# A change to a kernel

A Trainium2 kernel in raw Bass. Each change is traced through the code before it is run; then its result is given, and at the end why.

## The inputs

From the reference program:

~~~python
D_MODEL = 1024
BATCH = 1
SEQ = 256
DEPTH = 2
N_MIXERS = 2
N_MLSTM_LAYERS = (DEPTH + N_MIXERS - 1) // N_MIXERS
N_ATTN_LAYERS = DEPTH // N_MIXERS
MLSTM_HEADS = 4
MLSTM_QK_DIM = D_MODEL // (2 * MLSTM_HEADS)
MLSTM_V_DIM = D_MODEL // MLSTM_HEADS
MLSTM_CHUNK = 128
MLSTM_N_GATES = 4 * MLSTM_HEADS
MLSTM_IN_WIDTH = 2 * MLSTM_HEADS * MLSTM_QK_DIM + 2 * D_MODEL + MLSTM_N_GATES
FGATE_BIAS_LO = 3.0
FGATE_BIAS_HI = 6.0
ATTN_HEAD_DIM = 64
ATTN_Q_HEADS = D_MODEL // ATTN_HEAD_DIM
ATTN_KV_HEADS = 4
ATTN_GROUP = ATTN_Q_HEADS // ATTN_KV_HEADS
WINDOW = 128
ATTN_BLOCK = 128
ATTN_IN_WIDTH = (ATTN_Q_HEADS + 2 * ATTN_KV_HEADS) * ATTN_HEAD_DIM
ROPE_THETA = 10000.0
D_FF = -(-(8 * D_MODEL) // (3 * 256)) * 256
EPS = 1e-6
DEPTH_2 = 1
N_META = 16
BLOCK_Q = 128
RMS_EPS = 1e-6
MLA_HEADS = 16
MLA_Q_RANK = 256
MLA_KV_RANK = 128
MLA_NOPE_DIM = 64
MLA_ROPE_DIM = 32
MLA_V_DIM = 64
MLA_WIDTH = MLA_HEADS * MLA_V_DIM
FOX_HEADS = 16
FOX_HEAD_DIM = 64
def setup_inputs(seed=0):
    out = dict(first_inputs(seed))
    for name, value in second_inputs(seed + 1).items():
        if name != "x":
            out[name + "_2"] = value
    return out
def setup_inputs(seed=0):
    import zlib
    import numpy as np
    out = dict(_drawn_inputs(seed))
    spreads = {}
    factors = {'mlstm_norm_w': 3.129, 'attn_sink': 40.634, 'norm_ffn_w': 3.12}
    for name, (base, spread) in spreads.items():
        noise = np.random.default_rng([zlib.crc32(name.encode()), seed]).standard_normal(out[name].shape)
        drawn = base * np.exp(spread * noise) if base else spread * noise
        out[name] = __import__('jax').numpy.asarray(drawn.astype(out[name].dtype))
    for name, factor in factors.items():
        out[name] = (out[name] * factor).astype(out[name].dtype)
    return out
~~~

## The kernel

This version passes the check below. Parts that the changes do not touch are left out, as marked.

~~~python
from contextlib import ExitStack
import numpy as np
import concourse.bass as bass
from concourse import mybir
from concourse.alu_op_type import AluOpType as ALU
F32 = mybir.dt.float32
F32R = mybir.dt.float32r
I32 = mybir.dt.int32
ACT = mybir.ActivationFunctionType
AX = mybir.AxisListType.X
P = 128
R = 2
S = P * R
M = 16
L = M + S
D = 1024
KT = D // P
# ... lines 18 to 23 left out
NH = 16
FB = 11
TWO_PI = 2.0 * np.pi
C_MQ, C_MK, C_MV, C_MO, C_MOUT = 0, 1, 2, 4, 6
C_FFN = (8, 24)
C_AKV, C_AQ, C_AOUT = 19, 20, 22
C_C0, C_FK, C_FQ, C_FV, C_ZM, C_GA, C_BRM, C_ZF, C_GB, C_BRF, C_OUT = 35, 36, 38, 40, 42, 43, 46, 48, 49, 52, 54
N_CHUNKS = 56
STRIDE = {"zm": 2, "ga": 2, "zf": 3, "gb": 1}
U_GATES, U_DOWN, U_K, U_V, U_Q = 0, (1, 23), 45, 46, 47
# ... lines 34 to 36 left out
for _name, _n in (("norm_mix0", 8), ("norm_mix1", 8), ("norm_ffn0", 8), ("norm_ffn1", 8), ("mlstm_norm", 8),
                  ("pre_norm", 8), ("norm_final", 8), ("q_norm", 2), ("kv_norm", 1), ("b_gate", 4), ("fox_b", 1), ("inv_freq", 1),
# ... lines 39 to 41 left out
N_PC = _at
L0_CONST = 2 * P + H0 * P
L1_CONST = R * S
# ... lines 45 to 50 stand in the diff
RIDERS += [[("fq", 2 * n), ("fq", 2 * n + 1)] for n in range(4)]
RIDERS += token_major("fv", ts=(0, 1, 2)) + token_major("zm", (0,)) + token_major("ga", (0,))
RIDERS += token_major("zm", (1,)) + token_major("ga", (1,)) + token_major("brm") + token_major("zf", (0,)) + token_major("gb") + token_major("zf", (1,))
# ... lines 54 to 78 left out
USE = acc_plan()
# ... lines 80 to 82 left out
ST_TILES = {"x0": 8, "m_out": 8, "f0": 8, "x1": 8, "a_out": 8, "f1": 8, "u": 8, "cqkv": 3, "o_mla": 8, "o_fox": 8, "mixed": 8}
# ... lines 84 to 101 left out
ST = {}
_at = 0
for _name, _n in ST_TILES.items():
    ST[_name] = _at
# ... lines 106 to 108 left out
def two_blocks(nc, w_main, w_side, params, rows, c_l0, c_l1, c_b2, ident_d, x_d, meta_d, pos_d, out_d):
    ctx = ExitStack()
    with ctx:
# ... lines 112 to 115 left out
        bank = [ctx.enter_context(nc.psum_tensor(f"bank{i}", [P, 512], F32)) for i in range(8)]
# ... lines 117 to 127 left out
        x_hi = sb("x_hi", [P, KT, L], F32R)
        x_lo = sb("x_lo", [P, KT, L], F32R)
# ... lines 130 to 133 left out
        stat = sb("stat", [P, 32])
        small = sb("small", [P, 42])
        ffn_nat = sb("ffn_nat", [P, 2, R, 256])
        zero_r = g_hi[:, 512:512 + P]
        arena = sb("arena", [P, 17232])
        def ar(off, *shape):
            n = int(np.prod(shape))
            v = arena[:, off:off + n]
            names = "abcd"[:len(shape)]
            if len(shape) == 1:
                return v
            return v.rearrange(f"p ({' '.join(names)}) -> p {' '.join(names)}", **dict(zip(names[1:], shape[1:])))
        def pcol(name, k=0, n=1):
            return par[:, PC[name] + k:PC[name] + k + n]
# ... lines 148 to 151 left out
        cst_h = g_hi[:, :].rearrange("p (k t) -> p k t", k=3)
        cst_l = g_lo[:, :].rearrange("p (k t) -> p k t", k=3)
        XN = ar(4224, R, D)
# ... lines 155 to 171 left out
        cosT, sinT, a_o = ar(14720, S), ar(14976, S), ar(6272, R, D)
        a_sw, a_tmp, ang = ar(8320, 2, S), ar(8832, 2, S), ar(9344, 3, S)
        pos_i = ar(11648, S).bitcast(I32)
        a_sm, a_pt = ar(10112, 2, R, S), ar(11136, 4, P)
        fkT, fqT, f_v, f_vm = ar(0, 8, L), ar(2176, 8, S), s_raw[:, :, :], ar(6272, D)
        kT, v_m, v_mm = ar(7296, NH, L), ar(11648, R, D), ar(13696, D)
        o_fox, y_mix = ar(7296, R, D), ar(9344, R, D)
# ... lines 179 to 189 stand in the diff
        ncum = ffn_flat[0:NH, 512:512 + L]
        cum_hl, cum_sel = g_hi[:, 0:L], g_lo[:, 0:NH]
        r_row = ffn_nat[:, :, :, :].rearrange("p a r n -> p (a r n)")[:, 0:L]
        z_t = ffn_nat[:, :, :, :].rearrange("p a r n -> p a (r n)")
        row_g = ar(6272, D)
# ... lines 195 to 200 left out
        tp_ready, st_hi_ok, st_lo_ok = sem("tp_ready"), sem("st_hi_ok"), sem("st_lo_ok")
        xn_ready = sem("xn_ready")
        h_ready, h_half = sem("h_ready"), sem("h_half")
# ... lines 204 to 206 left out
        hg_ok = sem("hg_ok")
        rs_ok, rb_ps = sem("rs_ok"), sem("rb_ps")
        ss_ok = sem("ss_ok")
        in_landed, meta_landed, c0_landed, c1_landed, c2_landed = (
            sem("in_landed"), sem("meta_landed"), sem("c0_landed"), sem("c1_landed"), sem("c2_landed"))
# ... lines 212 to 227 left out
        k_ok, vz_ok, cum_ok = sem("k_ok"), sem("vz_ok"), sem("cum_ok")
        f_ps, f1_ok, f2_ok, ncum_ok, kpe_ps, kp_ok, kr_ps = (
            sem(n) for n in ("f_ps", "f1_ok", "f2_ok", "ncum_ok", "kpe_ps", "kp_ok", "kr_ps"))
# ... lines 231 to 233 left out
        def _(sp):
# ... lines 235 to 256 left out
            def ffn(layer):
                c0, u0 = C_FFN[layer] + 2, U_DOWN[layer] + 2
# ... lines 259 to 276 left out
            for i, (r, part) in enumerate(OUT_PARTS):
                sp.wait_ge(z_ok, Z_GATED + i + 1)
                sp.dma_start(out_rows[:, r, part], XN[:, r, part]).then_inc(out_landed, 16)
            sp.wait_ge(out_landed, 16 * len(OUT_PARTS))
        @block.gpsimd
        def _(pool):
# ... lines 283 to 290 left out
            for hh in range(H0):
# ... lines 292 to 305 left out
                pool.tensor_scalar(og, og, 1.0, None, ALU.add).then_inc(og1_ok, 1)
            pool.wait_ge(h_ready, 1)
            pool.dma_start(hm[0:M, :], meta_d).then_inc(meta_landed, 16)
            pool.dma_start(a_mask, c_l1.rearrange("p (r s) -> p r s", r=R)).then_inc(c1_landed, 16)
            pool.dma_start(pos_i[:, :], pos_d.to_broadcast([P, S])).then_inc(pos_landed, 16)
            pool.wait_ge(h_ready, 3)
# ... lines 312 to 320 stand in the diff
        def _(pe):
            def mm3(out, ah, al, bh, bl, first, last):
                pe.matmul(out, ah, bh, start=first, stop=False)
# ... lines 324 to 346 left out
            def part_b(c, key, b, t0, k0=0, k1=KT):
                bank_ = acc_wait(key) if k0 == 0 else acc[USE[key] % 2]
                for k in range(k0, k1):
                    if k % 4 == 0:
                        pe.wait_ge(w_lo_ok, 2 * c + k // 4 + 1)
                    ins = mm3(bank_[:, 0:L - t0], w_hi[:, c % 2, k, b * P:(b + 1) * P], w_lo[:, c % 2, k, b * P:(b + 1) * P],
                              x_hi[:, k, t0:L], x_lo[:, k, t0:L], k == 0, k == KT - 1)
                if k1 == KT:
                    done(ins, key)
# ... lines 356 to 358 left out
            def to_stationary(name, src, sem_, value, meta=None, ks=None):
                if sem_ is not None:
                    pe.wait_ge(sem_, value)
                for k in range(ST_TILES[name]) if ks is None else ks:
                    n = ST[name] + k
                    if n >= 2:
                        pe.wait_ge(st_lo_ok, n if tp_bank(n) is tp_bank(n - 1) else n - 1)
                    b = tp_bank(n)
                    if meta is not None:
                        pe.transpose(b[:, 0:M], meta(k), ident[0:M, 0:M])
                    for r in range(R):
                        ins = pe.transpose(b[:, M + r * P:M + (r + 1) * P], src(r, k), ident[:, :])
                    ins.then_inc(tp_ready, 1)
# ... lines 372 to 384 left out
            def st_wait(name, k=None):
                pe.wait_ge(st_lo_ok, ST[name] + (ST_TILES[name] if k is None else k + 1))
# ... lines 387 to 397 left out
            def rows_ready(value):
                return {0: lambda: pe.wait_ge(xn_ready, value)}
# ... lines 400 to 480 left out
            def ffn(layer, mixer):
                name, c0, u0 = f"ffn{layer}", C_FFN[layer], U_DOWN[layer]
                n0 = USE[(name, 0, 0)]
                def up(f, j, transposes):
                    slot = (c0 + j) % 2
                    for r in range(R):
                        b_ = (n0 + r) % 2
                        pe.wait_ge(acc_free[b_], (n0 + r) // 2 + f)
                        for k in range(KT):
                            if r == 0 and k % 4 == 0:
                                pe.wait_ge(w_lo_ok, 2 * (c0 + f) + k // 4 + 1)
# ... lines 492 to 505 left out
                def down(f, first=False, final=False):
                    pe.wait_ge(g_lo_ok, FB * layer + f + 1)
# ... lines 508 to 532 left out
                for k in range(KT):
# ... lines 534 to 536 left out
                    st_wait(f"f{layer}", k)
# ... lines 538 to 541 left out
                    if k % 4 == 0:
                        pe.wait_ge(w_lo_ok, 2 * c0 + k // 4 + 1)
# ... lines 544 to 557 left out
            streamed("x1", residual_rows, {0: lambda: pe.wait_ge(h_half, 1), 4: lambda: pe.wait_ge(h_ready, 2)},
                     [tiles_a(C_AKV, ("av", r), r, 256, 512) for r in range(R)])
            part_b(C_AKV, ("ak", 0), 0, M)
            pe.wait_ge(rs_ok, 2)
# ... lines 562 to 616 left out
            def tile_c0(i, t):
                return lambda k: part_a(C_C0, ("c0", i), t, k, k + 1, n1=KC0)
            pe.wait_ge(um_lo, 1)
            streamed("u", residual_rows, {0: lambda: pe.wait_ge(h_half, 2), 4: lambda: pe.wait_ge(h_ready, 4)},
                     [tile_c0(0, 2), tile_c0(1, 0)])
            part_a(C_C0, ("c0", 2), 1, 0, KT, n1=KC0)
            pe.wait_ge(ru_ok, 1)
# ... lines 624 to 631 stand in the diff
                ins = pe.transpose(bank[4][0:NH, a:a + n], cn[0:n, t, 448:464], ident[0:n, 0:n])
            ins.then_inc(f_ps, 1)
# ... lines 634 to 645 stand in the diff
                pe.wait_ge(s_lo_ok, U_K + 1)
                sl = U_K % 2
                done(mm3(b[:, 0:L], s_hi[:, sl, p * P:(p + 1) * P], s_lo[:, sl, p * P:(p + 1) * P],
                         cst_h[:, 2, :], cst_l[:, 2, :], True, True), ("uk", p))
# ... lines 650 to 737 left out
            pe.wait_ge(k_ok, 1)
# ... lines 739 to 791 left out
        def _(act):
            def split_main(c, slot):
                for g in range(2):
                    act.wait_ge(w_landed[g], 16 * c + 16)
                    act.activation(w_hi[:, slot, 4 * g:4 * g + 4, :], w_raw[:, g, :, :], ACT.Copy).then_inc(w_hi_ok, 1)
            def split_side(u, after=None):
                act.wait_ge(s_landed[u % 2], 16 * (u // 2 + 1))
                if after is not None:
                    act.wait_ge(acc_ready[USE[after] % 2], USE[after] // 2 + 1)
                act.activation(s_hi[:, u % 2, :], s_raw[:, u % 2, :], ACT.Copy).then_inc(s_hi_ok, 1)
# ... lines 802 to 805 left out
            def freed(ins, key):
                ins.then_inc(acc_free[USE[key] % 2], 1)
                if key in LAST and [key] not in RIDERS and LAST[key] + 2 < N_CHUNKS:
                    split_main(LAST[key] + 2, LAST[key] % 2)
# ... lines 810 to 812 left out
            def split_st(name, hi, scale=None, a=M, ks=None, after=None):
                for k in range(ST_TILES[name]) if ks is None else ks:
                    n = ST[name] + k
                    act.wait_ge(tp_ready, n + 1)
                    if after is not None and k == 0:
                        act.wait_ge(*after)
                    sc = 1.0 if scale is None else scale(k)
                    act.activation(hi(k), tp_bank(n)[:, a:L], ACT.Copy, scale=sc).then_inc(st_hi_ok, 1)
            def sums(name, src, after, value, scratch=XN):
                act.wait_ge(after, value)
                for r in range(R):
                    ins = act.activation(scratch[:, r, :], src[:, r, :], ACT.Square, accum_out=stat[:, r:r + 1])
                ins.then_inc(ss_ok, 1)
            def x_tile(t, a=M):
                return lambda k: t[:, k, a:L]
# ... lines 828 to 835 left out
            def split_half(c, slot, g):
                act.wait_ge(w_landed[g], 16 * c + 16)
                act.activation(w_hi[:, slot, 4 * g:4 * g + 4, :], w_raw[:, g, :, :], ACT.Copy).then_inc(w_hi_ok, 1)
# ... lines 839 to 858 left out
            for b in range(4):
                carry(mkT[:, b, :], ("mk", b), S)
                if b == 1:
# ... lines 862 to 864 left out
                    act.activation(row_b[0:H0, :, :], row_b[0:H0, :, :], ACT.Ln, bias=1.0).then_inc(fe_ok, 1)
            for c in range(2):
                for r in range(R):
                    if c == 0:
                        carry(v_aug[:, r, 0:2, 0:DV], ("mv", c, r))
                        act.wait_ge(kn_ps, r + 1)
                        act.activation(m_kn[:, r, :, :], bank[4][:, :].rearrange("p (a b) -> p a b", a=H0), ACT.Copy).then_inc(kn_ok, 1)
# ... lines 872 to 878 left out
            act.activation(mcol[:, 16:40], bank[5][:, 16:40], ACT.Exp).then_inc(mc_ok, 1)
            def squares(hh):
                act.wait_ge(n_done, 2 * hh + 2)
                for r in range(R):
                    ins = act.activation(m_sq[:, 4 * r + hh, :], XN[:, r, hh * DV:(hh + 1) * DV], ACT.Square,
                                         accum_out=stat[:, 4 * (hh // 2) + 2 * r + hh % 2:4 * (hh // 2) + 2 * r + hh % 2 + 1])
                if hh % 2:
                    ins.then_inc(ss_ok, 1)
            for hh in range(H0):
# ... lines 888 to 890 left out
                act.activation(m_ei[:, :, :], bank[2][:, 0:2 * P], ACT.Exp).then_inc(ei_ok, 1)
# ... lines 892 to 904 left out
                for d in range(2):
# ... lines 906 to 909 left out
                    act.activation(m_c[:, d, :], bank[5][:, 0:VW], ACT.Copy).then_inc(c_ok, 1)
                for r in range(R):
                    n = 4 * hh + 2 * r
                    act.wait_ge(rd_ok, 2 * hh + r + 1)
                    act.activation(XN[:, r, hh * DV:(hh + 1) * DV], n_bank[2 * r][:, 0:DV], ACT.Copy,
                                   scale=small[:, 2:3]).then_inc(hf_ok, 1)
# ... lines 916 to 918 left out
            def mixer_out(name, c, ffn_st, gain):
# ... lines 920 to 923 left out
                scale = lambda k: pcol(gain, k)
# ... lines 925 to 928 left out
            def ffn(layer, after):
                c0, u0, n0 = C_FFN[layer], U_DOWN[layer], USE[(f"ffn{layer}", 0, 0)]
                def gate(f):
                    for r in range(R):
                        act.wait_ge(acc_ready[(n0 + r) % 2], (n0 + r) // 2 + f + 1)
                        act.activation(ffn_nat[:, 0, r, :], acc[(n0 + r) % 2][:, 0:256], ACT.Silu,
                                       scale=stat[:, 24 + r:25 + r]).then_inc(silu_ok, 1)
                def turned(f):
                    act.wait_ge(g_tp, FB * layer + f + 1)
                    act.activation(ffh, bank[2][:, :], ACT.Copy).then_inc(g_hi_ok, 1)
                def block_(f, j, last=False):
                    turned(f - 1)
# ... lines 941 to 946 stand in the diff
                        act.wait_ge(s_landed[slot], 16 * (f + (u0 + s) // 2 + 1))
                        act.activation(s_hi[:, slot, :], s_raw[:, slot, :], ACT.Copy).then_inc(s_hi_ok, 1)
                act.wait_ge(rs_ok, 1 + 2 * layer)
                gate(0)
                split_main(c0 + 2, c0 % 2)
                with act.Fori(0, (FB - 1) // 2 - 1) as i:
                    block_(2 * i + 1, 1)
                    block_(2 * i + 2, 2)
                if layer == 0:
                    act.wait_ge(ang_ok, 1)
                    act.activation(sinT, ang[:, 0, :], ACT.Sin)
                    act.activation(cosT, ang[:, 1, :], ACT.Sin).then_inc(tab_ok, 1)
# ... lines 959 to 971 stand in the diff
                if i >= 2:
                    act.wait_ge(rot_ok, i - 1)
                for q in range(4):
                    ins = act.activation(a_sw[32 * (q ^ 1):32 * (q ^ 1) + 32, i % 2, :], b[32 * q:32 * q + 32, 0:S], ACT.Copy)
                ins.then_inc(sw_ok, 1)
                if key in LAST:
                    split_main(LAST[key] + 2, LAST[key] % 2)
# ... lines 979 to 988 left out
            act.activation(um[0:M, :], hm[0:M, :], ACT.Square, accum_out=stat[0:M, 0:1]).then_inc(ss_ok, 1)
# ... lines 990 to 993 left out
            def exps(n, tiles, s0, sink=None):
                act.wait_ge(nm_ok, n + 1)
                for r in range(R):
                    ins = act.activation(tiles(r), tiles(r), ACT.Exp, bias=small[:, s0 + 2 + r:s0 + 3 + r],
                                         accum_out=small[:, s0 + 4 + r:s0 + 5 + r])
# ... lines 999 to 1001 left out
            for n in range(-1, NH):
# ... lines 1003 to 1005 left out
                if n == 3:
                    act.wait_ge(um_g, 1)
                    act.activation(x_hi[:, :, 0:M], m_tmp, ACT.Copy).then_inc(um_hi, 1)
# ... lines 1009 to 1013 left out
                if n >= 0:
                    act.wait_ge(pt_ps, n + 1)
                    if n:
                        act.wait_ge(o_ps, n)
                    act.activation(a_pt[:, :, :], bank[5][:, :].rearrange("p (a b) -> p a b", a=4), ACT.Copy).then_inc(pt_ok, 1)
# ... lines 1019 to 1071 stand in the diff
                    i = ZN[key]
                    if i >= 2:
                        act.wait_ge(z_ok, z_count(i - 2))
                    act.activation(z_t[:, i % 2, :], b[:, :], ACT.Tanh,
                                   scale=half_u[:, key[2]:key[2] + 1]).then_inc(th_ok, 1)
                    if key in LAST and [key] not in RIDERS and LAST[key] + 2 < N_CHUNKS:
                        split_main(LAST[key] + 2, LAST[key] % 2)
                    return
                out = y_mix if key[0] == "ga" else XN
                freed(act.activation(out[:, key[2], key[1] * CH:(key[1] + 1) * CH], b[:, :], ACT.Tanh,
                                     scale=half_u[:, key[2]:key[2] + 1]), key)
# ... lines 1083 to 1085 left out
            def rider(key):
# ... lines 1087 to 1090 left out
                elif kind == "fv":
# ... lines 1092 to 1094 left out
                    if key[2] == 0:
                        act.wait_ge(vz_ok, 2)
# ... lines 1097 to 1108 left out
            def meta_turned(n):
                act.wait_ge(pt_ps, n + 1)
                act.wait_ge(o_ps, n)
                act.activation(pt[:, 384:640], bank[6][:, 0:2 * P], ACT.Copy).then_inc(ptm_ok, 1)
# ... lines 1113 to 1116 left out
            for n in range(2 * NH):
# ... lines 1118 to 1123 left out
                if n in MLA_TURNS:
                    split_st("o_mla", lambda k: y_hi[:, k, :], ks=MLA_TURNS[n])
                if n in FOX_TURNS:
                    split_st("o_fox", lambda k: y_hi[:, k, :], ks=FOX_TURNS[n])
                if keys:
                    rider(keys[-1])
# ... lines 1130 to 1135 stand in the diff
            split_st("o_fox", lambda k: y_hi[:, k, :], ks=(6, 7))
            for i, key in enumerate(TAIL_KEYS):
                if i == len(TAIL_KEYS) - 1:
                    split_st("mixed", x_tile(x_hi), lambda k: 0.5, ks=(0, 1))
                rider(key)
            acc_in(TAIL_KEYS[-1])
            split_both("mixed", lambda k: 0.5, C_OUT + 1, (C_OUT + 1) % 2, first=2)
            for c in range(2):
                for r in range(R):
# ... lines 1145 to 1147 left out
                    ins = act.activation(out_sq, o_fox[:, r, half], ACT.Square,
                                         accum_out=stat[:, 2 + 2 * r + c:3 + 2 * r + c])
                    if c == 1:
                        ins.then_inc(ss_ok, 1)
        @block.vector
        def _(dve):
            def rest_main(c, slot):
                for g in range(2):
                    dve.wait_ge(w_hi_ok, 2 * c + g + 1)
                    dve.tensor_tensor(w_lo[:, slot, 4 * g:4 * g + 4, :], w_raw[:, g, :, :],
                                      w_hi[:, slot, 4 * g:4 * g + 4, :], ALU.subtract).then_inc(w_lo_ok, 1)
            def rest_side(u):
                dve.wait_ge(s_hi_ok, u + 1)
                dve.tensor_tensor(s_lo[:, u % 2, :], s_raw[:, u % 2, :], s_hi[:, u % 2, :], ALU.subtract).then_inc(s_lo_ok, 1)
# ... lines 1162 to 1168 left out
            def rest_st(name, hi, lo, scale=None, a=M, ks=None):
                for k in range(ST_TILES[name]) if ks is None else ks:
                    n = ST[name] + k
                    dve.wait_ge(st_hi_ok, n + 1)
                    src = tp_bank(n)[:, a:L]
                    if scale is None:
                        ins = dve.tensor_tensor(lo(k), src, hi(k), ALU.subtract)
                    else:
                        ins = dve.scalar_tensor_tensor(out=lo(k), in0=src, scalar=scale(k), in1=hi(k),
                                                       op0=ALU.mult, op1=ALU.subtract)
                    ins.then_inc(st_lo_ok, 1)
            def rstd(name, parts, rows=P, first=0):
                i, n = RMS[name], sum(w for w, _ in parts)
                dve.wait_ge(ss_ok, i + 1)
                at = 0
                for w, width in parts:
                    dve.tensor_scalar(stat[0:rows, 8 + at:8 + at + w], stat[0:rows, first + at:first + at + w], 1.0 / width, EPS, ALU.mult, ALU.add)
                    at += w
                x, y, t = stat[0:rows, 8:8 + n], stat[0:rows, 16:16 + n], stat[0:rows, first:first + n]
                dve.drain()
                dve.tensor_scalar(y.bitcast(I32), x.bitcast(I32), -0.5, float(0x5F3759DF), ALU.mult, ALU.add)
                dve.tensor_scalar(x, x, -0.5, None, ALU.mult)
                for step in range(3):
                    dve.drain()
                    dve.tensor_tensor(t, y, y, ALU.mult)
                    dve.drain()
                    dve.tensor_tensor(t, t, x, ALU.mult)
                    dve.drain()
                    dve.scalar_tensor_tensor(out=y if step < 2 else stat[0:rows, 24:24 + n], in0=t, scalar=1.5, in1=y,
                                             op0=ALU.add, op1=ALU.mult)
                dve.drain()
            def root_col(k):
                return stat[:, 24 + k:25 + k]
            def x_tile(t, a=M):
                return lambda k: t[:, k, a:L]
            def rest_second(c, slot):
                dve.wait_ge(w_hi_ok, 2 * c + 2)
                dve.tensor_tensor(w_lo[:, slot, 4:8, :], w_raw[:, 1, :, :], w_hi[:, slot, 4:8, :], ALU.subtract).then_inc(w_lo_ok, 1)
# ... lines 1207 to 1220 left out
            def rest_half(c, slot, g):
                dve.wait_ge(w_hi_ok, 2 * c + g + 1)
                dve.tensor_tensor(w_lo[:, slot, 4 * g:4 * g + 4, :], w_raw[:, g, :, :],
                                  w_hi[:, slot, 4 * g:4 * g + 4, :], ALU.subtract).then_inc(w_lo_ok, 1)
            dve.wait_ge(in_landed, 48)
            rstd("x0", [(R, D)])
            scaled_rows(h).then_inc(xn_ready, 1)
# ... lines 1228 to 1285 left out
            def normed(pair):
# ... lines 1287 to 1295 left out
                ins.then_inc(xn_ready, 1)
            dve.wait_ge(c0_landed, 16)
            dve.wait_ge(mc_ok, 1)
            for hh in range(H0):
# ... lines 1300 to 1317 left out
                for r in range(R):
                    for d in range(2):
# ... lines 1320 to 1329 left out
                        if d == 0:
                            dve.reciprocal(small[:, 2:3], small[:, 1:2]).then_inc(rd_ok, 1)
                        else:
# ... lines 1333 to 1336 left out
                            dve.scalar_tensor_tensor(out=xs, in0=b[:, 0:DV], scalar=small[:, 3:4], in1=xs,
                                                     op0=ALU.mult, op1=ALU.add).then_inc(n_done, 1)
# ... lines 1339 to 1341 left out
            def mixer_out(name, ch, ffn_st, gain):
                for c in range(2):
                    for r in range(R):
# ... lines 1345 to 1347 left out
                        dve.tensor_tensor(hs, hs, b[:, :], ALU.add).then_inc(acc_free[USE[key] % 2], 1)
                        if (c, r) == (1, 1):
                            dve.drain().then_inc(h_ready, 1)
# ... lines 1351 to 1356 left out
                dve.drain().then_inc(rs_ok, 1)
# ... lines 1358 to 1384 left out
            def ffn(layer, after):
                c0, u0, n0 = C_FFN[layer], U_DOWN[layer], USE[(f"ffn{layer}", 0, 0)]
                def product(f):
                    for r in range(R):
                        b_ = (n0 + r) % 2
                        dve.wait_ge(silu_ok, 2 * FB * layer + 2 * f + r + 1)
                        dve.scalar_tensor_tensor(out=ffn_nat[:, 1, r, :], in0=acc[b_][:, 256:512], scalar=root_col(r),
                                                 in1=ffn_nat[:, 0, r, :], op0=ALU.mult, op1=ALU.mult).then_inc(acc_free[b_], 1)
                def turned(f):
                    dve.wait_ge(g_hi_ok, FB * layer + f + 1)
                    dve.tensor_tensor(ffl, bank[2][:, :].rearrange("p (k t) -> p k t", k=2), ffh,
                                      ALU.subtract).then_inc(g_lo_ok, 1)
                def block_(f, j, last=False):
                    turned(f - 1)
# ... lines 1399 to 1404 stand in the diff
                        dve.tensor_tensor(s_lo[:, slot, :], s_raw[:, slot, :], s_hi[:, slot, :],
                                          ALU.subtract).then_inc(s_lo_ok, 1)
                product(0)
                rest_main(c0 + 2, c0 % 2)
                if layer == 0:
                    angles()
                with dve.Fori(0, (FB - 1) // 2 - 1) as i:
                    block_(2 * i + 1, 1)
                    block_(2 * i + 2, 2)
# ... lines 1414 to 1419 stand in the diff
                        hs = h[:, r, cc * CH:(cc + 1) * CH]
                        ins = dve.tensor_tensor(hs, hs, bank[4 + 2 * r + cc][:, :], ALU.add)
# ... lines 1422 to 1431 stand in the diff
                dve.wait_ge(sw_ok, i + 1)
                dve.tensor_tensor(a_tmp[:, i % 2, :], acc[n % 2][:, 0:S], cosT, ALU.mult).then_inc(acc_free[n % 2], 1)
                dve.tensor_tensor(a_sw[:, i % 2, :], a_sw[:, i % 2, :], sinT, ALU.mult)
                dve.drain()
                dve.tensor_tensor(out, a_tmp[:, i % 2, :], a_sw[:, i % 2, :], ALU.add).then_inc(rot_ok, 1)
                after_key(key)
            def x1():
                rest_both("x1", lambda k: pcol("norm_mix1", k), C_AQ, C_AQ % 2, second=False)
                rstd("x1", [(R, D)])
                dve.drain().then_inc(rs_ok, 1)
# ... lines 1442 to 1457 left out
            dve.tensor_scalar(um[0:M, :], hm[0:M, :], stat[0:M, 24:25], None, ALU.mult).then_inc(um_ok, 1)
# ... lines 1459 to 1490 left out
            for n in range(-1, NH + 1):
# ... lines 1492 to 1497 left out
                if n == 3:
                    dve.wait_ge(um_ps, 1)
                    g = pcol("pre_norm", 0, KT)
                    dve.tensor_tensor(m_tmp, bank[6][:, 0:KT * M].rearrange("p (k t) -> p k t", k=KT),
                                      g.rearrange("p (k t) -> p k t", t=1).to_broadcast([P, KT, M]), ALU.mult).then_inc(um_g, 1)
                    dve.tensor_tensor(gain_u, g, pcol("norm_final", 0, KT), ALU.mult)
                    dve.wait_ge(um_hi, 1)
                    dve.tensor_tensor(x_lo[:, :, 0:M], m_tmp, x_hi[:, :, 0:M], ALU.subtract).then_inc(um_lo, 1)
                if n in AOUT_SPLITS:
                    rest_half(C_AOUT, C_AOUT % 2, AOUT_SPLITS.index(n))
# ... lines 1508 to 1510 left out
                    j = AQ_RIDERS.index(n)
                    rotated(6 + j, ("aq", 4 + j), aqT[:, 4 + j, :])
# ... lines 1513 to 1541 stand in the diff
            dve.drain()
            def keys_scaled(b):
                bk = acc_in(("fk", b))
                dve.tensor_tensor(fkT[:, b, :], bk[:, 0:L], r_row, ALU.mult).then_inc(acc_free[USE[("fk", b)] % 2], 1)
            def queries_scaled(b):
# ... lines 1547 to 1586 stand in the diff
                    dve.wait_ge(sc_ps, A2 + n - 1)
                dve.tensor_tensor(q_h[:, n % 2, :], b[:, 0:S], q_tab, ALU.mult).then_inc(acc_free[USE[("uq", n)] % 2], 1)
            def gate_rows():
                dve.tensor_copy(cum_hl[0:NH, :], ncum)
                dve.tensor_tensor(cum_sel, ident[:, 0:NH], ident[:, 64:64 + NH], ALU.add)
                dve.drain()
                dve.tensor_tensor(cum_hl[64:64 + NH, :], ncum, cum_hl[0:NH, :], ALU.subtract).then_inc(cum_ok, 1)
            def gate(key):
# ... lines 1595 to 1618 left out
                else:
                    dve.drain()
                    dve.tensor_tensor(y, y, g, ALU.add).then_inc(z_ok, 1)
# ... lines 1622 to 1625 left out
                       lambda r: b[:, 0:M + P] if r == 0 else b[:, M + P:416],
                       lambda r: c_mask[:, P:L] if r == 0 else c_mask)
            def head_out(n):
# ... lines 1629 to 1634 stand in the diff
                if n + 1 < 2 * NH:
# ... lines 1636 to 1641 stand in the diff
                if len(keys) == 2:
                    take[keys[0][0]](keys[0][1])
                if n:
                    head_out(n - 1)
                dve.wait_ge(pt_ps, A2 + n + 1)
                dve.tensor_copy(pt[:, 0:384], bank[5][:, 0:384]).then_inc(pt_ok, 1)
                if n in MLA_TURNS:
                    rest_st("o_mla", lambda k: y_hi[:, k, :], lambda k: y_lo[:, k, :], ks=MLA_TURNS[n])
# ... lines 1650 to 1653 left out
                elif keys:
                    gate(keys[-1])
                    after_key(keys[-1])
                for c, g in HALVES.get(n, ()):
# ... lines 1658 to 1663 stand in the diff
                out = o_fox[:, r, CH:D]
                dve.scalar_tensor_tensor(out=out, in0=z_t[:, r, :], scalar=half_u[:, r:r + 1], in1=out, op0=ALU.mult,
                                         op1=ALU.mult).then_inc(z_ok, 1)
            rest_half(C_BRF + 1, (C_BRF + 1) % 2, 0)
            rest_st("o_fox", lambda k: y_hi[:, k, :], lambda k: y_lo[:, k, :], ks=(4, 5))
            rest_half(C_BRF + 1, (C_BRF + 1) % 2, 1)
# ... lines 1670 to 1677 left out
            for c in range(2):
                half = slice(c * CH, (c + 1) * CH)
                for r in range(R):
# ... lines 1681 to 1685 left out
                    dve.wait_ge(ss_ok, RMS[f"post{r}"] + 1)
# ... lines 1687 to 1689 left out
                    for rr, part in OUT_PARTS:
                        if rr == r:
                            dve.scalar_tensor_tensor(out=XN[:, r, part], in0=XN[:, r, part], scalar=root_col(0),
                                                     in1=h[:, r, part], op0=ALU.mult, op1=ALU.add).then_inc(z_ok, 1)
def k_tiles(w):
    return w.reshape(-1, P, w.shape[1]).transpose(1, 0, 2)
def main_chunks(i):
# ... lines 1697 to 1719 left out
    cq, ckv, kpe, zm, fq, fk, fv, fl, zf, ga, gb = seg
# ... lines 1721 to 1765 left out
def constants():
# ... lines 1767 to 1778 left out
    k_tab = np.zeros((P, L))
# ... lines 1780 to 1804 left out
~~~

## The check

Each version is built for the chip and then run in the instruction-level simulator with its race detector on. The run must end, and the outputs must be finite and agree with the reference within bounds. A version can fail by a data race, a semaphore race, a deadlock, NaN or inf, wrong values, a read of memory that it has not written, or a refusal by the build. The simulator fills memory that was never written with NaN and refuses most reads of bytes that still belong to an earlier tile. The race detector takes semaphore waits and drains, with what follows from them, as order. Queue order serves between TensorE's matmuls and transposes, except in the row-tile case below; on another engine it does not order a compute instruction's write after an earlier compute instruction's read, whatever the distance. It also counts as data races, when nothing orders them, two engines on one PSUM bank and 32-partition quadrant, reads included; two matmuls from different row tiles of one tiling mode into one bank and quadrant; and two Pool instructions in which different Q7 cores both read or both write the same 16 partitions, the cores being counted from each operand's start partition. A wait on an engine's compute instruction covers its earlier compute instructions. Most reads of SBUF or PSUM bytes last written under another tensor's name are refused, padding included.

## Change 1, to the kernel above

~~~diff
--- before.py
+++ after.py
@@ -45,6 +45,8 @@
 B2_CONST = L + S + L + P
 KC0 = 464
 FK_EARLY = 4
+EARLY = (1,)
+LOGS_AT = 0
 def token_major(name, cs=(0, 1), ts=(0, 1)):
     return [[(name, c, t)] for c in cs for t in ts]
 RIDERS = [[("fk", b), ("fk", b + 1)] for b in range(FK_EARLY, 8, 2)]
@@ -179,11 +181,11 @@
         q_h, sm, pt = ar(14720, 2, S), ar(15232, 2, 416), ar(16064, 640)
         b2c, b2k = ar(16704, L + S), ar(15232, L + P)
         c_mask, q_tab, k_tab, k_sum = b2c[:, 0:L], b2c[:, L:], b2k[:, 0:L], b2k[:, L:]
-        cn, cqn = ar(7296, 3, KC0), ar(7296 + 3 * KC0, 3, 384)
+        cn, cqn = ar(11648, 3, KC0), ar(11648 + 3 * KC0, 3, 384)
         out_sq = ar(11648, CH)
         hm, um, m_tmp = ar(11904, D), ar(12928, D), ar(3328, KT, M)
-        sq = ar(11648, R, D)
-        gain_u, scale_u, half_u = pcol("norm_mix0", 0, KT), small[:, 32:34], small[:, 34:36]
+        sq = ar(9840, D)
+        gain_u, scale_u, half_u, fin_u = pcol("norm_mix0", 0, KT), small[:, 32:34], small[:, 34:36], small[:, 36:38]
         kp, f_row = ar(2560, L), ar(2832, 4, L)
         o_mla = XN
         ffn_flat = ffn_nat[:, :, :, :].rearrange("p a r n -> p (a r n)")
@@ -312,9 +314,10 @@
             pool.dma_start(b2c, c_b2[:, 0:L + S]).then_inc(c2_landed, 16)
             pool.dma_start(b2k, c_b2[:, L + S:]).then_inc(c2_landed, 16)
             pool.dma_start(row_g, rows[0]).then_inc(rowg_landed[0], 16)
-            pool.memset(v_mm, 0.0).then_inc(vz_ok, 1)
             pool.wait_ge(hg_ok, R)
             pool.memset(f_vm, 0.0).then_inc(vz_ok, 1)
+            pool.wait_ge(tp_ready, ST["cqkv"] + ST_TILES["cqkv"])
+            pool.memset(v_mm, 0.0).then_inc(vz_ok, 1)
             pool.wait_ge(o_ok, 3 * NH)
             pool.dma_start(row_g, rows[1]).then_inc(rowg_landed[1], 16)
         @block.tensor
@@ -624,8 +627,7 @@
             for r in range(R):
                 ins = pe.transpose(bank[6][:, r * P:(r + 1) * P], scale_u[:, r:r + 1].to_broadcast([P, P]), ident[:, :])
             ins.then_inc(ru_ps, 1)
-            for b in range(2):
-                part_b(C_FK, ("fk", b), b, 0)
+            part_b(C_FK, ("fk", 0), 0, 0)
             evacuated(("c0", 1), ("c0", 2))
             pe.wait_ge(c2_landed, 32)
             for t, a, n in ((0, 0, M), (1, M, P), (2, M + P, P)):
@@ -634,12 +636,17 @@
             for t, a, n in ((0, 0, M), (1, M, P), (2, M + P, P)):
                 ins = pe.transpose(bank[5][0:64, a:a + n], cn[0:n, t, 384:448], ident[0:n, 0:n])
             ins.then_inc(kpe_ps, 1)
-            for b in range(2, FK_EARLY):
-                part_b(C_FK, ("fk", b), b, 0)
-            to_stationary("cqkv", lambda r, k: cqn[:, 1 + r, k * P:(k + 1) * P], xn_ready, 4,
-                          meta=lambda k: cqn[0:M, 0, k * P:(k + 1) * P])
+            part_b(C_FK, ("fk", 1), 1, 0)
             pe.wait_ge(kp_ok, 1)
             pe.matmul(bank[6][:, 0:L], k_sum[0:64, :], kp[0:64, :], start=True, stop=True).then_inc(kr_ps, 1)
+            part_b(C_FK, ("fk", 2), 2, 0)
+            def cqkv_turn(*ks):
+                to_stationary("cqkv", lambda r, k: cqn[:, 1 + r, k * P:(k + 1) * P], xn_ready, 4,
+                              meta=lambda k: cqn[0:M, 0, k * P:(k + 1) * P], ks=ks)
+            cqkv_turn(0, 1)
+            part_b(C_FK, ("fk", 3), 3, 0, 0, KT // 2)
+            cqkv_turn(2)
+            part_b(C_FK, ("fk", 3), 3, 0, KT // 2, KT)
             st_wait("cqkv")
             for p in range(8):
                 b = acc_wait(("uk", p))
@@ -941,6 +948,8 @@
                     gate(f)
                     if not last:
                         split_main(c0 + f + 2, (c0 + j) % 2)
+                    elif layer in EARLY:
+                        split_half(c0 + FB + 1, c0 % 2, 0)
                     for s in range(2):
                         slot = (u0 + s) % 2
                         act.wait_ge(s_used, u0 + 2 * f + s - 2)
@@ -959,13 +968,13 @@
                 block_(FB - 2, 1)
                 block_(FB - 1, 2, last=True)
                 turned(FB - 1)
+                if layer in EARLY:
+                    split_half(c0 + FB + 1, c0 % 2, 1)
                 after()
-                if layer == 1:
-                    split_main(c0 + FB + 1, (c0 + 2) % 2)
-            def next_sides(layer):
+            def next_sides(layer, sides=(0, 1)):
                 u = U_DOWN[layer] + 2 * FB
                 act.wait_ge(s_used, u - 1)
-                for s in range(2):
+                for s in sides:
                     split_side(u + s)
             def swapped(i, key):
                 b = acc_in(key)
@@ -1019,53 +1028,62 @@
             split_both("a_out", None, C_AOUT + 1, (C_AOUT + 1) % 2)
             mixer_out("aout", C_AOUT, "f1", "norm_ffn1")
             def u_():
-                split_st("u", x_tile(x_hi), lambda k: gain_u[:, k:k + 1])
-                sums("fin", h, h_ready, 4, scratch=sq)
-                act.drain()
-                for r in range(R):
-                    act.wait_ge(hg_ok, r + 1)
-                    if r == 0:
-                        act.wait_ge(rs_ok, 4)
-                    ins = act.activation(sq[:, r, :], XN[:, r, :], ACT.Square, accum_out=stat[:, r:r + 1])
-                ins.then_inc(ss_ok, 1)
+                def square(row, col):
+                    act.drain()
+                    return act.activation(sq, row, ACT.Square, accum_out=stat[:, col:col + 1])
+                gains = lambda k: gain_u[:, k:k + 1]
+                split_st("u", x_tile(x_hi), gains, ks=range(4))
+                act.wait_ge(h_ready, 4)
+                square(h[:, 0, :], 0)
+                split_st("u", x_tile(x_hi), gains, ks=(4,))
+                square(h[:, 1, :], 1).then_inc(ss_ok, 1)
+                split_st("u", x_tile(x_hi), gains, ks=(5,))
+                next_sides(1, (0,))
+                split_st("u", x_tile(x_hi), gains, ks=(6,))
+                act.wait_ge(hg_ok, R)
+                square(XN[:, 0, :], 2)
+                split_st("u", x_tile(x_hi), gains, ks=(7,))
+                square(XN[:, 1, :], 3).then_inc(ss_ok, 1)
                 carry(cn[:, 0, :], ("c0", 0), KC0)
+                next_sides(1, (1,))
             ffn(1, u_)
             act.wait_ge(ru_ok, 1)
             for i in (1, 2):
                 carry(cn[:, i, :], ("c0", i), KC0, scale=scale_u[:, i - 1:i])
-                if i == 1:
-                    next_sides(1)
-            act.wait_ge(rs_ok, 5)
             act.drain()
             for i in range(3):
                 act.activation(cqn[:, i, 0:256], cn[:, i, 0:256], ACT.Square, accum_out=stat[:, i:i + 1])
                 ins = act.activation(cqn[:, i, 256:384], cn[:, i, 256:384], ACT.Square, accum_out=stat[:, 3 + i:4 + i])
             ins.then_inc(ss_ok, 1)
-            split_main(C_C0 + 2, C_C0 % 2)
+            act.activation(stat[:, 31:32], stat[:, 31:32], ACT.Exp, scale=0.0)
+            split_main(C_FK + 1, (C_FK + 1) % 2)
+            act.wait_ge(kr_ps, 1)
+            for a in range(0, NH, 4):
+                act.activation(kT[64:P, a:a + 4, :], bank[6][64:P, 0:L].rearrange("p (a l) -> p a l", a=1)
+                               .to_broadcast([64, 4, L]), ACT.Copy)
             split_st("cqkv", x_tile(cst_h, 0), lambda k: pcol("q_norm", k), a=0)
-            act.wait_ge(kr_ps, 1)
             for p in range(0, 8):
                 if USE[("uk", p)] % 2 == 0:
                     b = acc_in(("uk", p))
                     act.activation(kT[0:64, 2 * p, :], b[0:64, 0:L], ACT.Copy)
-                    freed(act.activation(kT[0:64, 2 * p + 1, :], b[64:P, 0:L], ACT.Copy), ("uk", p))
-                    a = 4 * (p // 2)
-                    ins = act.activation(kT[64:P, a:a + 4, :], bank[6][64:P, 0:L].rearrange("p (a l) -> p a l", a=1)
-                                         .to_broadcast([64, 4, L]), ACT.Copy)
-            ins.then_inc(k_ok, 1)
-            split_side(U_Q, after=("uk", 7))
-            act.wait_ge(f1_ok, 1)
-            act.activation(f_row[0:NH, 2, :], f_row[0:NH, 1, :], ACT.Exp, scale=-1.0)
-            act.drain()
-            act.activation(f_row[0:NH, 2, :], f_row[0:NH, 2, :], ACT.Ln, bias=1.0).then_inc(f2_ok, 1)
+                    ins = act.activation(kT[0:64, 2 * p + 1, :], b[64:P, 0:L], ACT.Copy)
+                    freed(ins, ("uk", p))
+            act.drain().then_inc(k_ok, 1)
             for i, t in enumerate((2, 0, 1)):
                 for cc in range(2):
                     if t == 2:
-                        act.wait_ge(vz_ok, 1)
+                        act.wait_ge(vz_ok, 2)
                         carry(v_mm[0:M, cc * CH:(cc + 1) * CH], ("uv", i, cc), rows=M)
                     else:
                         carry(v_m[:, t, cc * CH:(cc + 1) * CH], ("uv", i, cc))
+                if i == 0:
+                    split_side(U_Q, after=("uk", 7))
             split_side(U_Q + 1, after=("uv", 2, 1))
+            def forget_logs():
+                act.wait_ge(f1_ok, 1)
+                act.activation(f_row[0:NH, 2, :], f_row[0:NH, 1, :], ACT.Exp, scale=-1.0)
+                act.drain()
+                act.activation(f_row[0:NH, 2, :], f_row[0:NH, 2, :], ACT.Ln, bias=1.0).then_inc(f2_ok, 1)
             def gate_in(key):
                 b = acc_in(key)
                 if key in ZN:
@@ -1130,6 +1148,8 @@
                 turn_halves(n)
                 if n in (1, 5):
                     split_side(U_Q + 2 + n // 4, after=("uq", 3 + n // 4 * 4))
+                if n == LOGS_AT:
+                    forget_logs()
             split_half(C_BRF + 1, (C_BRF + 1) % 2, 0)
             split_st("o_fox", lambda k: y_hi[:, k, :], ks=(4, 5))
             split_half(C_BRF + 1, (C_BRF + 1) % 2, 1)
@@ -1399,6 +1419,8 @@
                     product(f)
                     if not last:
                         rest_main(c0 + f + 2, (c0 + j) % 2)
+                    elif layer in EARLY:
+                        rest_half(c0 + FB + 1, c0 % 2, 0)
                     for s in range(2):
                         slot = (u0 + s) % 2
                         dve.wait_ge(s_hi_ok, u0 + 2 * f + s + 1)
@@ -1414,6 +1436,8 @@
                 block_(FB - 2, 1)
                 block_(FB - 1, 2, last=True)
                 turned(FB - 1)
+                if layer in EARLY:
+                    rest_half(c0 + FB + 1, c0 % 2, 1)
                 for cc in range(2):
                     dve.wait_ge(s_used, u0 + 2 * FB - 2 + cc)
                     for r in range(R):
@@ -1422,10 +1446,8 @@
                     ins.then_inc(h_ready if cc else h_half, 1)
                 dve.drain()
                 after()
-                if layer == 1:
-                    rest_main(c0 + FB + 1, (c0 + 2) % 2)
-            def next_sides(layer):
-                for s in range(2):
+            def next_sides(layer, sides=(0, 1)):
+                for s in sides:
                     rest_side(U_DOWN[layer] + 2 * FB + s)
             def rotated(i, key, out):
                 n = USE[key]
@@ -1513,29 +1535,27 @@
             rest_both("a_out", None, C_AOUT + 1, (C_AOUT + 1) % 2)
             mixer_out("aout", C_AOUT, "f1", "norm_ffn1")
             def u_():
-                rest_st("u", x_tile(x_hi), x_tile(x_lo), lambda k: gain_u[:, k:k + 1], ks=range(4))
+                gains = lambda k: gain_u[:, k:k + 1]
+                rest_st("u", x_tile(x_hi), x_tile(x_lo), gains, ks=range(4))
                 dve.wait_ge(rowg_landed[0], 16)
                 for r in range(R):
                     dve.tensor_tensor(XN[:, r, :], h[:, r, :], row_g, ALU.mult).then_inc(hg_ok, 1)
-                    rest_st("u", x_tile(x_hi), x_tile(x_lo), lambda k: gain_u[:, k:k + 1], ks=range(4 + 2 * r, 6 + 2 * r))
+                    rest_st("u", x_tile(x_hi), x_tile(x_lo), gains, ks=(4 + r,))
+                next_sides(1, (0,))
+                rest_st("u", x_tile(x_hi), x_tile(x_lo), gains, ks=(6, 7))
                 rstd("fin", [(R, D)])
-                dve.tensor_copy(scale_u, stat[:, 24:26])
+                dve.tensor_copy(fin_u, stat[:, 24:26])
                 dve.tensor_tensor(half_u, stat[:, 24:26], stat[:, 24:26], ALU.mult)
-                dve.drain().then_inc(rs_ok, 1)
+                dve.drain()
                 dve.wait_ge(ss_ok, RMS["u"] + 1)
-                dve.tensor_tensor(stat[:, 0:R], stat[:, 0:R], half_u, ALU.mult)
-                dve.drain()
-                rstd("u", [(R, D)])
-                dve.tensor_copy(stat[:, 0:R], scale_u)
-                dve.drain()
-                dve.tensor_tensor(scale_u, scale_u, stat[:, 24:26], ALU.mult)
+                dve.tensor_tensor(stat[:, 2:4], stat[:, 2:4], half_u, ALU.mult)
+                dve.drain()
+                rstd("u", [(R, D)], first=2)
+                dve.tensor_tensor(scale_u, fin_u, stat[:, 24:26], ALU.mult)
                 dve.drain()
                 dve.tensor_scalar(half_u, scale_u, 0.5, None, ALU.mult).then_inc(ru_ok, 1)
+                next_sides(1, (1,))
             ffn(1, u_)
-            for r in range(R):
-                dve.tensor_scalar(h[:, r, :], XN[:, r, :], stat[:, r:r + 1], None, ALU.mult)
-            dve.drain().then_inc(rs_ok, 1)
-            next_sides(1)
             dve.memset(r_row[:, 0:M], 1.0)
             dve.wait_ge(ru_ps, 1)
             dve.tensor_copy(r_row[:, M:L], bank[6][:, 0:S])
@@ -1547,40 +1567,42 @@
                 bk = acc_in(("fq", b))
                 dve.scalar_tensor_tensor(out=fqT[:, b, :], in0=bk[:, 0:S], scalar=HD ** -0.5, in1=r_row[:, M:L],
                                          op0=ALU.mult, op1=ALU.mult).then_inc(acc_free[USE[("fq", b)] % 2], 1)
-            for b in range(2):
-                keys_scaled(b)
+            keys_scaled(0)
+            dve.wait_ge(kpe_ps, 1)
+            dve.wait_ge(c2_landed, 32)
+            dve.tensor_tensor(kp[0:64, :], bank[5][0:64, 0:L], k_tab[0:64, :], ALU.mult).then_inc(kp_ok, 1)
             rstd("cqkv", [(3, 256), (3, 128)])
             for i in range(3):
                 dve.tensor_scalar(cqn[:, i, 0:256], cn[:, i, 0:256], root_col(i), None, ALU.mult)
                 ins = dve.tensor_scalar(cqn[:, i, 256:384], cn[:, i, 256:384], root_col(3 + i), None, ALU.mult)
             ins.then_inc(xn_ready, 1)
+            keys_scaled(1)
+            rest_half(C_FK + 1, (C_FK + 1) % 2, 0)
+            keys_scaled(2)
+            rest_st("cqkv", x_tile(cst_h, 0), x_tile(cst_l, 0), lambda k: pcol("q_norm", k), a=0)
             dve.wait_ge(f_ps, 1)
             fr = [f_row[0:NH, i, :] for i in range(4)]
             dve.tensor_scalar(fr[0], bank[4][0:NH, 0:L], par[0:NH, PC["fox_b"]:PC["fox_b"] + 1], None, ALU.add)
+            keys_scaled(3)
             dve.drain()
             dve.scalar_tensor_tensor(out=fr[1], in0=fr[0], scalar=-1.0, in1=fr[0], op0=ALU.mult, op1=ALU.max).then_inc(f1_ok, 1)
-            dve.memset(fr[3], 1.0)
-            dve.wait_ge(kpe_ps, 1)
-            dve.wait_ge(c2_landed, 32)
-            dve.tensor_tensor(kp[0:64, :], bank[5][0:64, 0:L], k_tab[0:64, :], ALU.mult).then_inc(kp_ok, 1)
-            for b in range(2, FK_EARLY):
-                keys_scaled(b)
-            rest_st("cqkv", x_tile(cst_h, 0), x_tile(cst_l, 0), lambda k: pcol("q_norm", k), a=0)
             for p in range(8):
                 if USE[("uk", p)] % 2 == 1:
                     b = acc_in(("uk", p))
                     dve.tensor_copy(kT[0:64, 2 * p, :], b[0:64, 0:L])
                     dve.tensor_copy(kT[0:64, 2 * p + 1, :], b[64:P, 0:L]).then_inc(acc_free[USE[("uk", p)] % 2], 1)
             rest_side(U_Q)
-            rest_main(C_C0 + 2, C_C0 % 2)
-            dve.wait_ge(f2_ok, 1)
-            dve.drain()
-            dve.scalar_tensor_tensor(out=fr[1], in0=fr[0], scalar=0.0, in1=fr[2], op0=ALU.min, op1=ALU.subtract)
-            dve.drain()
-            dve.tensor_tensor_scan(fr[2], fr[3], fr[1], 0.0, ALU.mult, ALU.add)
-            dve.drain()
-            dve.tensor_scalar(ncum, fr[2], -1.0, None, ALU.mult).then_inc(ncum_ok, 1)
-            rest_side(U_Q + 1)
+            rest_half(C_FK + 1, (C_FK + 1) % 2, 1)
+            def forget_sums():
+                dve.memset(fr[3], 1.0)
+                dve.wait_ge(f2_ok, 1)
+                dve.drain()
+                dve.scalar_tensor_tensor(out=fr[1], in0=fr[0], scalar=0.0, in1=fr[2], op0=ALU.min, op1=ALU.subtract)
+                dve.drain()
+                dve.tensor_tensor_scan(fr[2], fr[3], fr[1], 0.0, ALU.mult, ALU.add)
+                dve.drain()
+                dve.tensor_scalar(ncum, fr[2], -1.0, None, ALU.mult)
+                dve.drain()
             def query(n):
                 b = acc_in(("uq", n))
                 if n >= 2:
@@ -1629,6 +1651,7 @@
                 attended(A2 + n, (o_mla if n < NH else o_fox)[:, :, n % NH * HD:(n % NH + 1) * HD])
             for n in range(3):
                 query(n)
+            rest_side(U_Q + 1)
             head_masked(0)
             for n in range(2 * NH):
                 keys = RIDERS[n]
@@ -1636,6 +1659,8 @@
                     head_masked(n + 1)
                 if n + 3 < NH:
                     query(n + 3)
+                if n == LOGS_AT + 2:
+                    forget_sums()
                 if n + 3 == NH - 1:
                     gate_rows()
                 take = {"fk": keys_scaled, "fq": queries_scaled}
@@ -1658,6 +1683,10 @@
                     rest_half(c, c % 2, g)
                 if n in (1, 5):
                     rest_side(U_Q + 2 + n // 4)
+                if n == 0:
+                    for r in range(R):
+                        dve.tensor_scalar(h[:, r, :], XN[:, r, :], fin_u[:, r:r + 1], None, ALU.mult)
+                    dve.drain()
             head_out(2 * NH - 1)
             dve.drain()
             for r in range(R):
~~~

### Trace

1. Hunks in order.
- `EARLY = (1,)` and `LOGS_AT = 0` are added.
- `cn` and `cqn` move to 11648 and 13040, `sq` becomes one row at 9840, and `fin_u = small[:, 36:38]` is new.
- Pool: `memset(v_mm)` goes after `f_vm`, behind `tp_ready`.
- PE: `fk` 0..3 are interleaved with the c0 transposes, `kr` and the `cqkv` turns.
- ACT ffn: halves of chunk `c0 + FB + 1` move into the last block. `next_sides` takes `sides`.
- ACT `u_`: squares are interleaved with `u` tiles. `cqkv`, a new Exp on `stat[:, 31:32]`, and the `kT`, `v_mm` and log work are reordered.
- DVE mirrors these. `rs_ok` and `ncum_ok` increments go, `forget_sums` moves to n = 2, and the `h` scaling moves to the end of n = 0.

2. Arena bytes, in columns. `cn` is 3*464 = 1392, so 11648..13040; `cqn` is 1152, so 13040..14192. `kT` is 7296..11648, so the overlap with it is gone. The new overlaps are `v_m` 11648..13696 and `v_mm` 13696..14720. Could `memset(v_mm)` destroy `cqn` before it is read? Pool waits `tp_ready >= ST["cqkv"] + 3`, which the third tile's transpose raises, and PE is the last reader. The `v_m` carries follow `uv` matmuls, issued after `st_wait("cqkv")`; cn's ACT and DVE readers precede `xn_ready`. Both overlaps are ordered.

3. `vz_ok`: `f_vm` now gives 1 and `v_mm` gives 2. ACT waits 2 before `v_mm[0:M]`, and the `fv` rider waits 2 also. All increments come from Pool in order, so neither wait can be met wrongly.

4. Early chunk. Layer 1 has c0 = 24, so `c0 + FB + 1` = 36 = `C_FK`, slot 0. Middle block f = 9 splits chunk 35 in slot 1; last block f = 10 splits 36 half 0 after `gate(10)`, which waits both `acc_ready`, so PE is done with chunk 34 in slot 0. DVE waits `w_hi_ok` 73 and 74. Chunk 36's load must not sit behind units 45 and 46 in SP's queue; the deciding SP lines are left out. The printed starts `C_FFN[layer] + 2` and `U_DOWN[layer] + 2` pair chunk 36 with 45 and 46, without showing which comes first.

5. Sides. `next_sides` waits `s_used` u-1 = 44 for units 45 and 46. In the loop unit v waits v-2, so unit 46 needs 44. One value covers both calls.

6. `u_` order. ACT: tiles 0..3, h0 square, tile 4, h1 square, tile 5, side 45, tile 6, `hg_ok` 2, XN0 square, tile 7. DVE: tiles 0..3, XN0, tile 4, XN1, tile 5, side 45, tiles 6 and 7. XN1 precedes DVE's side wait, so `hg_ok` 2 arrives; PE's tile 6 needs at most tile 5's remainder, which also precedes it. There is no cycle. `sq` rewrites are separated by `act.drain()`. The second sums use columns 2 and 3, and `rstd("u", ..., first=2)` reads those; `fin_u` and `half_u` are taken before the drain that precedes overwriting column 24.

7. Middle sequence. PE: fk0, f and kpe transposes, fk1, kr, fk2, turns 0 and 1, fk3 first half, turn 2, fk3 second half. DVE: key 0, `kp`, cqkv rstd, `xn_ready`, key 1, half of chunk 37, key 2, `rest_st`, key 3. ACT raises cqkv's `ss_ok` before it waits `kr_ps`, and splits 37 before that wait too. Turn 2 waits at most tile 1's remainder, given after key 2. Bank 6: DVE copied `r_row` out before `kp_ok`, so `kr` overwrites it in order. The choice of `tp_bank` is left out.

8. Late logs. `f_row` is 2832..3920 and `fqT` 2176..4224. RIDERS 0 and 1 are `fk`; index 2 is the first `fq`. At n = 2 `forget_sums()` stands before `take`, and it ends in a drain. `f2_ok` orders ACT's reads of `fr[1]`. `ncum` is read in `gate_rows` at n = 12 on DVE. No printed line waits for the dropped `ncum_ok`.

9. Late `h`. `XN` is also `o_mla`. The scaling is at the end of n = 0, while `head_out(0)` runs at n = 1 after the drain. `fin_u` must survive `head_masked(0)` and `(1)`; the columns these use in `small` are left out, so this stays undecided.

10. The new instruction `act.activation(stat[:, 31:32], stat[:, 31:32], ACT.Exp, scale=0.0)`. Who wrote column 31 first? `stat` is `sb("stat", [P, 32])`. `rstd` writes 8+n, 16+n and 24+n; the widest printed call is `rstd("cqkv", [(3, 256), (3, 128)])`, n = 6, reaching columns 24..29, and it comes after or beside this Exp anyway. `squares` fills 0..7, and a pair of heads gives four sums, so `rstd` there reaches 27. `sums`, `out_sq` and the meta row stay at or below 5. `gate` only reads 24 and 25. No printed memset touches `stat`, so nothing printed writes column 31. A hidden memset is possible but not shown.

11. Does `scale=0.0` make the read harmless? The Trainium skill's ScalarE page gives `func(scale * in + bias)` as an affine applied to each input, with NaN mapping to NaN for exp. Zero times NaN is NaN, and the input is still fetched. The result goes back to column 31 only, so the outputs do not carry it, but the fetch reads bytes that were never written. Its neighbours on ACT are the cqkv squares and `split_main(C_FK + 1, ...)`; neither writes the column.

12. Weighing. The waits, slots and overlaps that can be traced close. Three points rest on unseen lines: SP's order, `fin_u`'s columns, and any initial write of `stat`. The one place where the printed lines positively lack a writer is column 31, met on every schedule just after the cqkv squares. The forecast is a refusal for a read of unwritten memory. A version that passes would need a hidden write of that column.

Verdict before the run: it reads memory that it has not written, or goes out of bounds (chance of passing: 45 in 100).

### Result

The version passed the check. It also gave the right result on a Trainium2 chip.

## Why change 1 passed

A near version failed with a data race:

~~~text
RaceCondition: Single-core race (core 0)
WRITE(arena) without proper synchronization with prior op READ(arena) which is Activation instruction #473, but this WRITE is only synchronized with Activation instructions through #471.
Prior Instruction I-5806 : ACT Activation out=[dt.float32@arena_set+8944:[[17232, 128], [1, 128]], dt.float32@stat_set+3:[[32, 128], [1, 1]]] in=[dt.float32@arena_set+7552:[[17232, 128], [1, 128]], 0, 1, 0] func=ActivationFunctionType.Square 
Current Instruction I-5817 : ACT Activation wait:S[kr_ps]>=1 out=[dt.float32@arena_set+1110144:[[17232, 64], [1, 1088]]] in=[dt.float32@bank6_set+32768:[[512, 64], [0, 4], [1, 272]], 0, 1, 0] func=ActivationFunctionType.Copy 
~~~

From that version to this one (the hunks that bear on the fault; 2 others are left out):

~~~diff
--- before.py
+++ after.py
@@ -182,8 +182,8 @@
         b2c, b2k = ar(16704, L + S), ar(15232, L + P)
         c_mask, q_tab, k_tab, k_sum = b2c[:, 0:L], b2c[:, L:], b2k[:, 0:L], b2k[:, L:]
-        cn, cqn = ar(7296, 3, KC0), ar(7296 + 3 * KC0, 3, 384)
+        cn, cqn = ar(11648, 3, KC0), ar(11648 + 3 * KC0, 3, 384)
         out_sq = ar(11648, CH)
         hm, um, m_tmp = ar(11904, D), ar(12928, D), ar(3328, KT, M)
-        sq = ar(11648, R, D)
+        sq = ar(9840, D)
         gain_u, scale_u, half_u, fin_u = pcol("norm_mix0", 0, KT), small[:, 32:34], small[:, 34:36], small[:, 36:38]
         kp, f_row = ar(2560, L), ar(2832, 4, L)
@@ -315,7 +315,8 @@
             pool.dma_start(b2k, c_b2[:, L + S:]).then_inc(c2_landed, 16)
             pool.dma_start(row_g, rows[0]).then_inc(rowg_landed[0], 16)
-            pool.memset(v_mm, 0.0).then_inc(vz_ok, 1)
             pool.wait_ge(hg_ok, R)
             pool.memset(f_vm, 0.0).then_inc(vz_ok, 1)
+            pool.wait_ge(tp_ready, ST["cqkv"] + ST_TILES["cqkv"])
+            pool.memset(v_mm, 0.0).then_inc(vz_ok, 1)
             pool.wait_ge(o_ok, 3 * NH)
             pool.dma_start(row_g, rows[1]).then_inc(rowg_landed[1], 16)
@@ -1028,20 +1029,20 @@
             mixer_out("aout", C_AOUT, "f1", "norm_ffn1")
             def u_():
-                def square(row, r, col):
-                    return act.activation(sq[:, r, :], row, ACT.Square, accum_out=stat[:, col:col + 1])
+                def square(row, col):
+                    act.drain()
+                    return act.activation(sq, row, ACT.Square, accum_out=stat[:, col:col + 1])
                 gains = lambda k: gain_u[:, k:k + 1]
                 split_st("u", x_tile(x_hi), gains, ks=range(4))
                 act.wait_ge(h_ready, 4)
-                square(h[:, 0, :], 0, 0)
+                square(h[:, 0, :], 0)
                 split_st("u", x_tile(x_hi), gains, ks=(4,))
-                square(h[:, 1, :], 1, 1).then_inc(ss_ok, 1)
+                square(h[:, 1, :], 1).then_inc(ss_ok, 1)
                 split_st("u", x_tile(x_hi), gains, ks=(5,))
                 next_sides(1, (0,))
                 split_st("u", x_tile(x_hi), gains, ks=(6,))
-                act.drain()
                 act.wait_ge(hg_ok, R)
-                square(XN[:, 0, :], 0, 2)
+                square(XN[:, 0, :], 2)
                 split_st("u", x_tile(x_hi), gains, ks=(7,))
-                square(XN[:, 1, :], 1, 3).then_inc(ss_ok, 1)
+                square(XN[:, 1, :], 3).then_inc(ss_ok, 1)
                 carry(cn[:, 0, :], ("c0", 0), KC0)
                 next_sides(1, (1,))
@@ -1072,5 +1073,5 @@
                 for cc in range(2):
                     if t == 2:
-                        act.wait_ge(vz_ok, 1)
+                        act.wait_ge(vz_ok, 2)
                         carry(v_mm[0:M, cc * CH:(cc + 1) * CH], ("uv", i, cc), rows=M)
                     else:
~~~

The easiest place to break was the early key fill. `act.activation(kT[64:P, a:a + 4, :], bank[6][64:P, 0:L]...` now waits only for `kr_ps`, a few instructions behind the cqkv squares on the same engine. That semaphore follows `kp_ok`, which the vector engine raises before `rstd("cqkv", ...)` waits for those squares, so it does not order them.

The near version kept `cn` at 7296. I-5806 reads column 7552, which is `cn[:, 0, 256:384]`. I-5817 writes partitions 64 to 127 from column 7296 (1110144 - 64*17232), four rows of 272, up to 8384. The check's rule, that queue order outside TensorE does not order a compute instruction's write after an earlier compute instruction's read, makes this a race.

Here `cn, cqn = ar(11648, 3, KC0), ar(11648 + 3 * KC0, 3, 384)` starts exactly where `kT` ends. The earlier passing kernel overlapped too, but filled those rows after `acc_in(("uk", p))`, which follows the cqkv turns and so the squares.

The move has its own costs. `sq` leaves 11648 for one row at 9840, with `act.drain()` before each use. `v_mm` overlaps `cqn`, so its memset waits for all three cqkv turns and the carry waits for `vz_ok` 2.

The trace in hindsight. Steps 11 and 12 went wrong. From step 10's "No printed memset touches `stat`" they took column 31 as unwritten, closing on an absence, although step 10 itself allowed an unseen writer. The pass, under a check that fails a version for such reads, shows the column was not unwritten there; which line wrote it is not printed. The printed text did not support ranking this as met "on every schedule": it shows a read with no visible writer, which is an open point, not a fault. The new value goes only back to that column, as step 11 said.

Step 2 noted "the overlap with it is gone" but did not say why the move was needed: step 7 lists ACT's wait on `kr_ps`, yet no step tested the fill's write against the squares' earlier reads of `cn`. Comparing the 7296 start of `kT` with the old `cn`, and seeing that `kp_ok` comes before the cqkv `rstd`, would have shown it. No step placed `sq` (9840 to 10864) inside `kT` either; the drain before the cqkv squares orders that for ACT's own `kT` writes. Step 2's list of new overlaps was also incomplete: `pos_i`, `hm` and `um` (11648 to 13952) share columns with the moved `cn` and `cqn`. Step 1 put both halves of chunk 36 in the last block, but half 1 comes after `turned(FB - 1)`.

To carry over. When a write is moved earlier on an ACT queue behind a new semaphore, check that the semaphore's chain or an explicit drain covers that engine's own earlier reads of the same bytes, or that the buffers no longer overlap; then check what the relocated buffer newly overlaps.
